# A change to a kernel

A Trainium2 kernel in raw Bass. Each change is traced through the code before it is run; then its result is given, and at the end why.

## The inputs

From the reference program:

~~~python
D_MODEL = 2048
BATCH = 1
SEQ = 256
DEPTH = 1
D_MIX = D_MODEL
HEAD_DIM = 128
ATT_HEADS = (D_MIX // 2) // HEAD_DIM
D_ATT = ATT_HEADS * HEAD_DIM
D_RNN = D_MIX - D_ATT
RNN_BLOCKS = 8
RNN_BLOCK = D_RNN // RNN_BLOCKS
CONV_WIDTH = 4
LRU_C = 8.0
Q_BLOCK = 128
COL_Q = 0
COL_K = COL_Q + D_ATT
COL_V = COL_K + D_ATT
COL_F = COL_V + D_ATT
COL_RX = COL_F + ATT_HEADS
COL_RG = COL_RX + D_RNN
D_IN_PROJ = COL_RG + D_RNN
N_GROUPS = 4
EXPERTS_PER_GROUP = 8
N_EXPERTS = N_GROUPS * EXPERTS_PER_GROUP
TOP_K_INNER = 2
D_EXPERT = D_MODEL // 8
D_PLE = 256
FORGET_BIAS_INIT = 2.0
EPS = 1e-6
N_HEADS_DIFF = 6
N_HEADS_MOBA = 4
N_HEADS_DIL = 6
N_SELF_HEADS = N_HEADS_DIFF + N_HEADS_MOBA + N_HEADS_DIL
W_DIFF = N_HEADS_DIFF * HEAD_DIM
W_MOBA = N_HEADS_MOBA * HEAD_DIM
W_DIL = N_HEADS_DIL * HEAD_DIM
MIX_WIDTH = W_DIFF + W_MOBA + W_DIL
DIFF_QK_DIM = HEAD_DIM // 2
MOBA_BLOCK = 256
MOBA_TOPK = 3
MOBA_Q_CHUNK = 64
DIL_PAIRS = ((128, 1), (512, 4), (2048, 16))
N_MEM = 256
def setup_inputs(seed=0):
    out = dict(first_inputs(seed))
    for name, value in second_inputs(seed + 1).items():
        if name != "x":
            out[name + "_2"] = value
    return out
def setup_inputs(seed=0):
    import zlib
    import numpy as np
    out = dict(_drawn_inputs(seed))
    spreads = {}
    factors = {'mix_norm': 3.053,
     'q_norm': 5.334,
     'k_norm': 5.74,
     'b_rec_gate': 8.0,
     'b_in_gate': 8.0,
     'ple_norm': 8.0,
     'g_mix_2': 3.879,
     'diff_lambda_2': 5.557,
     'diff_subln_2': 6.719,
     'g_cross_2': 8.0,
     'g_mem_2': 8.0,
     'g_ffn_2': 4.649,
     'conv_b_2': 31.081,
     'g_final_2': 7.756}
    for name, (base, spread) in spreads.items():
        noise = np.random.default_rng([zlib.crc32(name.encode()), seed]).standard_normal(out[name].shape)
        drawn = base * np.exp(spread * noise) if base else spread * noise
        out[name] = __import__('jax').numpy.asarray(drawn.astype(out[name].dtype))
    for name, factor in factors.items():
        out[name] = (out[name] * factor).astype(out[name].dtype)
    return out
~~~

## The kernel

This version passes the check below. Parts that the changes do not touch are left out, as marked.

~~~python
import math
from contextlib import ExitStack
import numpy as np
import concourse.bass as bass
from concourse import mybir
F32 = mybir.dt.float32
F32R = mybir.dt.float32r
BF16 = mybir.dt.bfloat16
I32 = mybir.dt.int32
ALU = mybir.AluOpType
ACT = mybir.ActivationFunctionType
AX_X = mybir.AxisListType.X
P = 128
S = 256
# ... lines 15 to 17 left out
HEADS1 = 8
# ... lines 19 to 88 left out
    def at(self, k=0, div=1, mul=1):
        v = (self.n + k) // div * mul
        if self.i is None:
            return v
        assert self.per % div == 0
        turn = self.per // div * mul
        return self.i * turn + (v - self.start * turn)
def program(nc, I, out):
    ctx = ExitStack()
    with ctx:
        def sb(name, shape, dt=F32):
            return ctx.enter_context(nc.sbuf_tensor(name, shape, dt))
        def sem(name):
            return ctx.enter_context(nc.semaphore(name))
# ... lines 103 to 122 left out
        def at(name, kb, shape, dt=F32):
            off = int(kb * 1024)
            assert off + (2 if dt == BF16 else 4) * int(np.prod(shape[1:])) <= size, (name, off, shape, size)
            return nc.alloc_sbuf_tensor_at(name, shape, dt, offset=base + off)
        raw = at("raw", 0, [P, RING, CHUNK])
        wlo = at("wlo", 0, [P, RING, CHUNK], F32R)
        whi = at("whi", 32, [P, RING, CHUNK], F32R)
        mw = at("mw", 0, [P, 2 * RING, CHUNK])
        ring_w = [mw[:, g:g + 4, :] for g in GROUP]
        xhl = at("xhl", 64, [P, 2, KT, S], F32R)
        xh, xl = xhl[:, 0, :, :], xhl[:, 1, :, :]
        xp = at("xp", 64, [P, KT, PACK])
        junk_f = at("junk_f", 66, [P, TT, 1536])
        ring_size = 96 * 1024
        base, size = base + ring_size, size - ring_size
        hs = at("hs", 0, [P, TT, D])
        junk_ra = at("junk_ra", 57, [P, 1536])
        junk_la = at("junk_la", 63, [P, 512])
        junk_lv = at("junk_lv", 47, [P, 512])
        junk_rv = at("junk_rv", 41, [P, 1536])
        diag = at("diag", 91.5, [P, TT, P])
        rowR = at("rowR", 90.125, [P, S])
        qk1 = at("qk1", 0, [P, 16, S])
        sq1 = at("sq1", 16, [P, 16, S])
        v1 = at("v1", 16, [P, TT, 1024])
        rxp = at("rxp", 32, [P, RNN_T, 4 + S])
        a_t = at("a_t", 32, [P, RNN_T, S])
        rxc = at("rxc", 41, [P, RNN_T, S])
        gel = at("gel", 49, [P, RNN_T, S])
        r_t = at("r_t", 57, [P, RNN_T, S])
        i_t = at("i_t", 65, [P, RNN_T, S])
        w_rec = at("w_rec", 73, [P, RNN_T, P])
        w_ing = at("w_ing", 77, [P, RNN_T, P])
# ... lines 156 to 161 stand in the diff
        turn = at("turn", 49, [P, 2, 4, P], F32R)
        inv = at("inv", 53, [P, 512])
        inv_l = at("inv_l", 53, [P, 512], F32R)
        inv_h = at("inv_h", 55, [P, 512], F32R)
        o1 = at("o1", 0, [P, 2, HEADS1, S], F32R)
        rnn_h = at("rnn_h", 32, [P, RNN_T, S], F32R)
        rnn_l = at("rnn_l", 49, [P, RNN_T, S], F32R)
        den = at("den", 76, [P, 2, 512])
        z_f = at("z_f", 69, [8, S])
        z_n = at("z_n", 70, [8, S])
        z_y = at("z_y", 71, [8, S])
        z_z = at("z_z", 72, [8, S])
        z_q = at("z_q", 57, [8, S])
        z_s = at("z_s", 58, [8, S])
        z_1 = at("z_1", 59, [8, S])
        t1 = [at("sneg1", 57, [P, 2, 512]), at("e1", 61, [P, 2, 512]), at("pt1", 65, [P, 2, 512])]
        rt_raw = at("rt_raw", 73, [P, KT * N_ROUTER + 92])
        rt_hi = at("rt_hi", 76, [P, KT * N_ROUTER + 92], F32R)
        rt_lo = at("rt_lo", 79, [P, KT * N_ROUTER + 92], F32R)
        lgT = at("lgT", 16, [P, S])
        lg = at("lg", 17, [P, TT, N_ROUTER])
        comb = at("comb", 18, [P, TT, N_EXPERTS])
        oh1 = at("oh1", 18.5, [P, TT, N_EXPERTS])
        oh2 = at("oh2", 19, [P, TT, N_EXPERTS])
        em = at("em", 19.5, [P, TT, N_EXPERTS])
        key = at("key", 20, [P, TT, N_EXPERTS])
        desc = at("desc", 20.5, [P, TT, N_EXPERTS])
        desc4 = at("desc4", 21, [P, TT, N_GROUPS])
        g_sh = at("g_sh", 21.25, [P, TT, N_GROUPS])
# ... lines 191 to 262 left out
        zero = at("zero", 44, [P, S])
        junk_c = at("junk_c", 48, [P, TT, D])
        FA = FF_T - 2
        ah = at("ah", 0, [P, FA, S], F32R)
        al = at("al", FA, [P, FA, S], F32R)
        gpad = at("gpad", 2 * FA, [P, 2, 2 + S])
        cv = at("cv", 2 * FA + 2.0625, [P, 2, S])
        af = at("af", 2 * FA + 4.0625, [P, 2, S])
        gfin = at("gfin", 2 * FA, [P, D])
        acc = [ctx.enter_context(nc.psum_tensor(f"acc{b}", [P, 1024], F32)) for b in range(2)]
        tp = [ctx.enter_context(nc.psum_tensor(f"tp{b}", [P, 512], F32)) for b in range(2)]
        ps = [ctx.enter_context(nc.psum_tensor(f"ps{b}", [P, 512], F32)) for b in range(2)]
        wide_banks = dict(score=[acc[b][:, k * 512:(k + 1) * 512] for b in range(2) for k in range(2)], probs=tp, outs=ps)
        beside_blocks = dict(score=ps, probs=tp[0:1], outs=tp[1:2])
        frev_d = nc.dram_tensor("frev_d", (N_SELF, 384), F32, kind="Internal").ap()
        skew_d = nc.dram_tensor("skew_d", (N_SELF, P, 384), F32, kind="Internal").ap()
        raw_in = [sem(f"raw_in{r}") for r in range(RING)]
        hi_ready, lo_ready = sem("hi_ready"), sem("lo_ready")
        chunk_used = sem("chunk_used")
        acc_free = [sem(f"acc_free{b}") for b in range(2)]
        act_step, dve_step = sem("act_step"), sem("dve_step")
        x_in = [sem(f"x_in{i}") for i in range(4)]
        vec_in, ident_in = sem("vec_in"), sem("ident_in")
        small_in, lam_in, gates_in, late_in = sem("small_in"), sem("lam_in"), sem("gates_in"), sem("late_in")
        consts = sem("consts")
        n_ss0, n_ss1, n_rms = sem("n_ss0"), sem("n_ss1"), sem("n_rms")
        n_inv, n_diag, n_early = sem("n_inv"), sem("n_diag"), sem("n_early")
        fin_scaled = sem("fin_scaled")
        y_half, w_last = sem("y_half"), sem("w_last")
# ... lines 292 to 297 stand in the diff
        la_ready, a_ready, lru_q, lru_root, gel_ready = (sem(n) for n in
                                                         ("la_ready", "a_ready", "lru_q", "lru_root", "gel_ready"))
        sq_ready, ms_mm, ms_root, qk_ready = sem("sq_ready"), sem("ms_mm"), sem("ms_root"), sem("qk_ready")
        inv_ready, inv_hi, inv_lo, inv_mm = (sem(n) for n in ("inv_ready", "inv_hi", "inv_lo", "inv_mm"))
        rnn_ready, rnn_hi, rnn_lo = sem("rnn_ready"), sem("rnn_hi"), sem("rnn_lo")
        s_mm, s_max, s_exp, p_ready = sem("s_mm"), sem("s_max"), sem("s_exp"), sem("p_ready")
        pt_mm, pt_copy, o_mm, o_hi, o_lo = sem("pt_mm"), sem("pt_copy"), sem("o_mm"), sem("o_hi"), sem("o_lo")
        o_sq = sem("o_sq")
        rt_in, rt_split, rt_mm, rt_copy, rt_tp, rt_read, rt_e = (sem(n) for n in
                                                                 ("rt_in", "rt_split", "rt_mm", "rt_copy", "rt_tp", "rt_read", "rt_e"))
        silu_ready, hid_ready, hid_lo = sem("silu_ready"), sem("hid_ready"), sem("hid_lo")
        moe_in, xh_ready, xl_ready, packed_ready = (sem(n) for n in ("moe_in", "xh_ready", "xl_ready", "packed_ready"))
        taken_ready, rank_mm, slots_ready = sem("taken_ready"), sem("rank_mm"), sem("slots_ready")
        t_done = sem("t_done")
        x_copied = sem("x_copied")
        t_read = [sem(f"t_read{b}") for b in range(3)]
        last_done, last_added = sem("last_done"), sem("last_added")
        w_in_g = [sem(f"w_in_g{r}") for r in range(len(GROUP) + 2)]
        w_used = sem("w_used")
        w_ready, y_hi, y_ready = sem("w_ready"), sem("y_hi"), sem("y_ready")
        ov_list, ov_in, ov_pe, ov_act, ov_dve = (sem(n) for n in ("ov_list", "ov_in", "ov_pe", "ov_act", "ov_dve"))
        p_in, pT_ready, gate_ready = sem("p_in"), sem("pT_ready"), sem("gate_ready")
        half_done = sem("half_done")
        b_mm, b_f, b_out, b_rows, b_in = (sem(n) for n in ("b_mm", "b_f", "b_out", "b_rows", "b_in"))
        mem_in, km_ready, vm_ready, qc_ready = sem("mem_in"), sem("km_ready"), sem("vm_ready"), sem("qc_ready")
        cv_ready, sil2, af_ready, a_hi, a_lo = (sem(n) for n in ("cv_ready", "sil2", "af_ready", "a_hi", "a_lo"))
        rt_pad = sem("rt_pad")
        ple_prod, conv2 = sem("ple_prod"), sem("conv2")
        gf_in, fin_ready, out_done = sem("gf_in"), sem("fin_ready"), sem("out_done")
# ... lines 327 to 494 left out
        def _(pool):
# ... lines 496 to 508 left out
            pool.dma_start(f_raw[:, 0:KT * 8], I["w_f"]).then_inc(late_in, 16)
            pool.dma_start(negsel[:, :, :], I["negsel"]).then_inc(late_in, 16)
            pool.dma_start(causal[:, :], I["causal"]).then_inc(late_in, 16)
# ... lines 512 to 516 left out
            pool.wait_ge(o_lo, HEADS1)
# ... lines 518 to 530 left out
            pool.wait_ge(o_mm, HEADS1 + 1)
# ... lines 532 to 539 left out
        M1 = HEADS1
        M2 = sum(comps2)
        def operands2(u, c):
            q, k = tiles2(u)
            if u < N_DIFF:
                part = slice(64 * c, 64 * c + 64)
                return qk2[part, q, :], qk2[part, k, :]
# ... lines 547 to 554 left out
        AT = [dict(units=HEADS1, comps=[1] * HEADS1, causal=True, m0=0, u0=0, t=t1, held=2, **beside_blocks),
              dict(units=N_SELF, comps=comps2, causal=True, m0=M1, u0=HEADS1, t=t2, held=2, **beside_blocks),
              dict(units=N_MEM_HEADS, comps=[1] * N_MEM_HEADS, causal=False, m0=M1 + M2, u0=HEADS1 + N_SELF, t=t3, held=4,
# ... lines 558 to 585 left out
        def _(pe):
# ... lines 587 to 589 left out
            def three(o, wh, wl, ah_, al_, first, last, weights_stationary):
# ... lines 591 to 593 left out
                for j, (w, a) in enumerate(pairs):
                    lhsT, rhs = (w, a) if weights_stationary else (a, w)
                    mm = pe.matmul(o, lhsT, rhs, start=first and j == 0, stop=last and j == 2, skip_group_check=True)
# ... lines 597 to 608 left out
            def both_terms(out, wh, wl, ahl, k, first, last, tiles):
                for ct in range(tiles):
                    pe.matmul(out(ct).rearrange("p (m n) -> p m n", m=2), wh[:, ct * P:ct * P + P], ahl[:, :, k, :], start=first,
                              stop=False, skip_group_check=True)
                for ct in range(tiles):
                    mm = pe.matmul(out(ct)[:, S:2 * S], wl[:, ct * P:ct * P + P], ahl[:, 0, k, :], start=False, stop=last,
                                   skip_group_check=True)
# ... lines 616 to 684 left out
            def spread_rows():
                pe.wait_ge(n_diag, spreads.n + 1)
                for t in range(TT):
                    mm = pe.matmul(ps[1][:, t * P:t * P + P], mean[:, :], diag[:, t, :], start=True, stop=True,
                                   skip_group_check=True)
                mm.then_inc(n_spread, 1)
                spreads.n += 1
            def run_in(count):
                for _ in range(count):
                    pe.matmul(ps[0][:, 0:P], mean[:, :], mean[:, :], start=True, stop=True, skip_group_check=True)
# ... lines 695 to 724 left out
            def scored(a, s, operands, scores_extra=None):
                A = AT[a]
                for c in range(A["comps"][s]):
# ... lines 728 to 733 left out
                    for t, (c0, c1, _) in enumerate(spans(A)):
                        w = c1 - c0
                        mm = pe.matmul(o[:, c0:c1], q[:, t * P:t * P + P], k[:, 0:w], start=True,
                                       stop=scores_extra is None, skip_group_check=True)
# ... lines 738 to 750 left out
            def valued(a, u, v):
# ... lines 752 to 758 left out
                if A["causal"]:
                    pe.matmul(o[:, 0:S], v(0), pt[:, 0:S], start=True, stop=False, skip_group_check=True)
                    mm = pe.matmul(o[:, P:S], v(1), pt[:, S:S + P], start=False, stop=True, skip_group_check=True)
                else:
                    pe.matmul(o[:, 0:S], v(0), pt[:, 0:S], start=True, stop=False, skip_group_check=True)
                    mm = pe.matmul(o[:, 0:S], v(1), pt[:, S:2 * S], start=False, stop=True, skip_group_check=True)
# ... lines 765 to 789 left out
            for t in range(RNN_T):
                if t >= 2:
                    pe.wait_ge(gate_read, t - 1)
                pe.matmul(ps[t % 2][:, 0:S], w_rec[:, t, :], rxc[:, t, :], start=True, stop=True, skip_group_check=True)
                pe.matmul(ps[t % 2][:, S:2 * S], w_ing[:, t, :], rxc[:, t, :], start=True, stop=True,
                          skip_group_check=True).then_inc(gate_mm, 1)
# ... lines 796 to 804 left out
                           k == 0, k == KT - 1, True)
            mm.then_inc(f_done, 1)
            pe.wait_ge(gate_read, RNN_T)
            def qk_means(b):
                pe.wait_ge(sq_ready, 2 * b + 2)
                for j in range(4):
                    g = 4 * b + j
                    mm = pe.matmul(ps[0][32 * j:32 * j + 32, :], pick[:, 31 - b:63 - b],
                                   sq1[:, 2 * g:2 * g + 2, :].rearrange("p a b -> p (a b)"), start=b == 0, stop=b == 1,
                                   skip_group_check=True)
                if b == 1:
                    mm.then_inc(ms_mm, 1)
            def qk_spread(i):
                if i == 0:
                    pe.wait_ge(inv_lo, 1)
                if i >= 2:
                    pe.wait_ge(qk_ready, i - 1)
                g = QK_ORDER[i]
                pe.matmul(ps[i % 2][:, :], turn[:, g // 4, g % 4, :], inv_h[:, :], start=True, stop=False, skip_group_check=True)
                pe.matmul(ps[i % 2][:, :], turn[:, g // 4, g % 4, :], inv_l[:, :], start=False, stop=True,
                          skip_group_check=True).then_inc(inv_mm, 1)
            def means(c):
                if c in (1, 3):
                    qk_means(c // 2)
            def spreads_on(c):
                if c == 0:
                    qk_spread(0)
                if c < 7:
                    qk_spread(c + 1)
# ... lines 834 to 842 stand in the diff
                    c = rg.n % 4
                    if c == 0:
                        rg_out.append(take())
                    feature_chunk(rg_out[-1], xhl, c)
                    rg.n += 1
            pe.wait_ge(qk_ready, 8)
            attend(0, lambda u, c: (qk1[:, u, :], qk1[:, HEADS1 + u, :]),
                   lambda u: lambda kt: v1[:, kt, u * P:u * P + P], minus_c, rg_blocks)
            def mix1(k):
                if k < HEADS1:
                    return o1[:, 0, k, :], o1[:, 1, k, :]
                return rnn_h[:, k - HEADS1, :], rnn_l[:, k - HEADS1, :]
            def mix1_ready(c):
                if c < HEADS1 // 2:
                    pe.wait_ge(o_lo, 2 * c + 2)
                else:
                    pe.wait_ge(rnn_lo, 1 if c < KT // 2 - 1 else 2)
            added1 = added_before(0)
            def beside_mix(c):
                if c < MADE1:
                    added1(c)
                    norm_step(h, norms.n, c)
            tokens(mix1, before=mix1_ready)
            tokens(mix1)
            tokens(mix1)
            tokens(mix1, before=beside_mix)
            before = leading(h, added1, rows=False, made=MADE1, begin=3)
            pe.wait_ge(rt_split, 1)
            for k in range(KT):
# ... lines 872 to 886 left out
            pe.matmul(ps[0][:, 0:32], tri_b[:, :], taken[:, 0, :], start=True, stop=True, skip_group_check=True)
            pe.matmul(ps[0][:, 32:64], ones_b[:, :], taken[:, 0, :], start=True, stop=False, skip_group_check=True)
            pe.matmul(ps[0][:, 32:64], tri_b[:, :], taken[:, 1, :], start=False, stop=True, skip_group_check=True)
            pe.matmul(ps[0][:, 64:96], ones_b[:, :], taken[:, 0, :], start=True, stop=False, skip_group_check=True)
            pe.matmul(ps[0][:, 64:96], ones_b[:, :], taken[:, 1, :], start=False, stop=True,
                      skip_group_check=True).then_inc(rank_mm, 1)
# ... lines 893 to 901 left out
            def gather(kt):
# ... lines 903 to 905 left out
                for m in range(2 * TT):
                    mm = pe.matmul(o[:, :], x_k[m // TT][:, m % TT, kt, :], g_pack[:, m % TT, :], start=m == 0,
                                   stop=m == 2 * TT - 1, skip_group_check=True)
                mm.then_inc(t_done, 1)
            def scatter(g, k):
# ... lines 911 to 914 left out
                pe.matmul(o[:, :], GT[:, g % 2, q], yh[:, cs], start=True, stop=False, skip_group_check=True)
                pe.matmul(o[:, :], GT[:, g % 2, q], yl[:, cs], start=False, stop=True, skip_group_check=True).then_inc(t_done, 1)
            def transpose(g):
# ... lines 918 to 922 left out
                for t in range(TT):
                    mm = pe.matmul(o[:, S + t * P:S + (t + 1) * P], G[:, t, pair_cols(g)], ident_b[:, :], start=True,
                                   stop=True, skip_group_check=True)
                mm.then_inc(t_done, 1)
            def weights():
                o = use()
                for g in range(PAIRS):
                    for m in range(3 * TT):
                        mm = pe.matmul(o[:, 2 * g:2 * g + 2], G[:, m % TT, pair_cols(g)], c3[:, m // TT, m % TT, 2 * g:2 * g + 2],
                                       start=m == 0, stop=m == 3 * TT - 1, skip_group_check=True)
                mm.then_inc(t_done, 1)
            def gate_up(g, i):
# ... lines 935 to 946 left out
                for k in range(8):
                    for e in range(2):
                        r = slice(64 * e, 64 * e + 64)
                        x_e = xg_turn[g % 2][:, c % 2 * 8 + k, r] if g else xg_first[c % 2][:, k, r]
                        mm = pe.matmul((up_out(g) if c // 2 else ps[0][:, 0:256])[r, :], x_e,
                                       w[:, 2 * e + k // 4, k % 4 * 256:(k % 4 + 1) * 256], start=c % 2 == 0 and k == 0,
                                       stop=c % 2 == 1 and k == 7, skip_group_check=True)
                mm.then_inc(w_used, 1)
            def last_scatter(k):
# ... lines 956 to 962 left out
                pe.matmul(last_sum[k], GT[:, (PAIRS - 1) % 2, q], yh[:, cs], start=True, stop=False, skip_group_check=True)
                pe.matmul(last_sum[k], GT[:, (PAIRS - 1) % 2, q], yl[:, cs], start=False, stop=True,
                          skip_group_check=True).then_inc(last_done, 1)
            def overflow():
                pe.wait_ge(ov_list, 1)
                count = pe.value_load(over_i[0:1, 0:1], min_val=0, max_val=MAX_OVER)
                with pe.If(count > 0):
# ... lines 970 to 978 left out
                    with pe.Fori(0, count) as i:
                        for m in range(4):
                            o = ((ps[0], ps[1]), (acc[1][:, 0:512], acc[1][:, 512:1024]))[m // 2]
                            pe.wait_ge(ov_in, i * OV_IN + (16 * m + 16))
                            for q in range(PACK // P):
                                c = q % 2 * 256 + m % 2 * P
                                for k in range(KT):
                                    mm = pe.matmul(o[q // 2][:, c:c + P], xp[:, k, q * P:(q + 1) * P], ov_w[:, k, :],
                                                   start=k == 0, stop=k == KT - 1, skip_group_check=True)
                            mm.then_inc(ov_pe, 1)
                        pe.wait_ge(ov_dve, i * OV_DVE + 1)
                        for m in range(2):
                            for q in range(PACK // P):
                                mm = pe.matmul(tp[0][:, m * S:(m + 1) * S], ov_hid[:, q, m * P:(m + 1) * P], ov_gt[:, q, :],
                                               start=q == 0, stop=q == PACK // P - 1, skip_group_check=True)
# ... lines 994 to 997 left out
                        for k in range(8):
# ... lines 999 to 1002 left out
                            for m in range(2):
                                mm = pe.matmul(acc[0][:, k % 2 * 512:k % 2 * 512 + 512],
                                               hid_o[:, m * S + k % 2 * P:m * S + k % 2 * P + P],
                                               w2[:, m * 1024 + k // 2 % 2 * 512:m * 1024 + k // 2 % 2 * 512 + 512], start=m == 0, stop=m == 1,
                                               skip_group_check=True)
                            mm.then_inc(ov_pe, 1)
                        pe.wait_ge(ov_dve, i * OV_DVE + OV_DVE)
            def down(g, j):
# ... lines 1011 to 1017 left out
                for c in range(2):
                    if step == N_STEPS - 1 and c == 1:
                        pe.wait_ge(w_last, 32)
                    for b in range(2):
                        for e in range(2):
                            r = slice(64 * e, 64 * e + 64)
                            n5 = slice(b * 512, b * 512 + 512)
                            mm = pe.matmul(acc[c][r, n5], hid_t[:, j, r], w[:, 2 * e + c, n5], start=j == 0, stop=j == 1,
                                           skip_group_check=True)
# ... lines 1027 to 1082 left out
            def mixed_chunk(c):
# ... lines 1084 to 1087 left out
                else:
                    pe.wait_ge(o_lo, HEADS1 + 2 * c + 2)
# ... lines 1090 to 1114 left out
            def beside_heads(s, half):
                g = s - NORM2
                if half == 0 and 0 <= g < N_DIFF // 2:
# ... lines 1118 to 1120 left out
                    pe.matmul(ps[(m + 1) % 2][:, :], mean[:, :], qk2[:, N_DIFF + 2 * g:N_DIFF + 2 * g + 2, :].rearrange("p a b -> p (a b)"),
                              start=True, stop=True, skip_group_check=True).then_inc(ms_mm, 1)
# ... lines 1123 to 1164 left out
            tokens(heads3, 2, lambda c: pe.wait_ge(o_lo, HEADS1 + N_SELF + 2 * c + 2))
# ... lines 1166 to 1187 left out
        def _(act):
# ... lines 1189 to 1193 left out
            def split(k):
# ... lines 1195 to 1200 left out
                act.activation(whi[:, m % RING, :], raw[:, m % RING, :], ACT.Copy).then_inc(hi_ready, 1)
# ... lines 1202 to 1205 left out
            def own(ins):
                ins.then_inc(act_step, 1)
                steps.n += 1
# ... lines 1209 to 1226 left out
            def norm_part(hi, g):
                k = norms.n
                act.wait_ge(n_tp, 8 * k + g + 1)
                for j in range(2):
                    kt = 2 * g + j
                    o = act.activation(hi[:, kt, :], tp[g % 2][:, j * S:(j + 1) * S], ACT.Copy,
# ... lines 1233 to 1261 left out
            def copied(a, u):
# ... lines 1263 to 1268 left out
                act.activation(pt[:, u % A["held"], 0:w], bank(A, "probs", u)[:, 0:w], ACT.Copy).then_inc(pt_copy, 1)
# ... lines 1270 to 1275 left out
                        outputs(s - 3)
                    beside(s, 0)
                    if 1 <= s <= N:
                        copied(a, s - 1)
                    beside(s, 1)
                outputs(N - 1)
            act.wait_ge(consts, 1)
            act.activation(warm[:, :], eps[:, :], ACT.Copy)
            act.wait_ge(vec_in, 16)
            def first_splits(g):
                if g == 1:
                    split(0)
                    split(1)
                elif g in (3, 5):
                    split(g // 2 + 1)
                elif g == 7:
                    consume(1)
            norm_parts(xh, first_splits)
            consume(3)
            for i in range(4):
                act.wait_ge(x_in[i], 32)
            norm_rows(h, hs[:, 0, :])
            consume(4)
            consume(8)
            bl.n += 4
            act.wait_ge(lam_y, 1)
            act.activation(lru_t[:, 1, :], lru_t[:, 0, :], ACT.Exp, scale=-1.0).then_inc(lam_e, 1)
            act.wait_ge(lam_dot, 2)
            act.activation(lam[:, 2:4], lam[:, 0:2], ACT.Exp).then_inc(lam_e, 1)
            act.wait_ge(late_in, 48)
            act.activation(f_hi[:, :], f_raw[:, :], ACT.Copy).then_inc(f_z, 1)
            row_of = ident[:, :].rearrange("p (j r) -> p r j", j=4)[:, 0:2, :].unsqueeze(3).to_broadcast([P, 2, 4, P])
            act.activation(turn[:, :, :, :], row_of, ACT.Copy)
            consume(8)
            for t in range(RNN_T):
                act.wait_ge(gate_mm, t + 1)
                act.activation(r_t[:, t, :], ps[t % 2][:, 0:S], ACT.Sigmoid, bias=col(V_BREC + t))
                act.activation(i_t[:, t, :], ps[t % 2][:, S:2 * S], ACT.Sigmoid, bias=col(V_BIN + t)).then_inc(gate_read, 1)
            def decay(b):
                two_t = slice(2 * b, 2 * b + 2)
                act.wait_ge(la_ready, b + 1)
                act.activation(a_t[:, two_t, :], r_t[:, two_t, :], ACT.Exp, scale=-1.0)
                act.activation(r_t[:, two_t, :], r_t[:, two_t, :], ACT.Tanh).then_inc(a_ready, 1)
            def root(b):
                two_t = slice(2 * b, 2 * b + 2)
                act.wait_ge(lru_q, b + 1)
                act.activation(r_t[:, two_t, :], r_t[:, two_t, :], ACT.Sqrt).then_inc(lru_root, 1)
            def squares(b):
                for c in range(2):
                    act.wait_ge(acc_free[bl.n % 2], bl.n // 2 + 1)
                    bl.n += 1
                act.activation(sq1[:, 4 * b:4 * b + 4, :], qk1[:, 4 * b:4 * b + 4, :], ACT.Square).then_inc(sq_ready, 1)
            act.wait_ge(b_out, 16)
            consume(4)
            squares(0)
            decay(0)
            consume(4)
            root(0)
            decay(1)
            consume(4)
            squares(1)
            root(1)
            consume(4)
            decay(2)
            consume(4)
            squares(2)
            root(2)
            decay(3)
# ... lines 1344 to 1349 stand in the diff
            act.wait_ge(ms_mm, 1)
            act.activation(inv[:, :], ps[0][:, :], ACT.Sqrt, bias=eps[:, 0:1]).then_inc(ms_root, 1)
            consume(2)
            act.wait_ge(inv_ready, 1)
            act.activation(inv_h[:, :], inv[:, :], ACT.Copy).then_inc(inv_hi, 1)
            consume(10)
            bl.n += 2
            def out1(u):
                act.wait_ge(o_mm, u + 1)
                act.activation(o1[:, 0, u, :], bank(AT[0], "outs", u)[:, 0:S], ACT.Copy).then_inc(o_hi, 1)
            def gelu(tiles, blocks):
                for _ in range(blocks):
                    act.wait_ge(acc_free[bl.n % 2], bl.n // 2 + 1)
                    bl.n += 1
                act.activation(gel[:, tiles, :], gel[:, tiles, :], ACT.Gelu_apprx_tanh).then_inc(gel_ready, 1)
            def rg_blocks(s, half):
                consume(FILL1[s] - 1 if half else 1)
                if half and s == HEADS1:
                    gelu(slice(0, 6), 3)
            attend(0, out1, rg_blocks)
            act.wait_ge(rnn_ready, 1)
            act.activation(rnn_h[:, 0:6, :], gel[:, 0:6, :], ACT.Copy).then_inc(rnn_hi, 1)
            gelu(slice(6, 8), 1)
            act.wait_ge(rnn_ready, 2)
            act.activation(rnn_h[:, 6:8, :], gel[:, 6:8, :], ACT.Copy).then_inc(rnn_hi, 1)
            consume(8)
            act.wait_ge(rt_in, 16)
            act.wait_ge(rt_pad, 1)
            act.activation(rt_hi[:, :], rt_raw[:, :], ACT.Copy).then_inc(rt_e, 1)
            consume(8)
            act.wait_ge(p_in, 16)
            act.activation(pT_h[:, :, :], pT[:, :, :], ACT.Copy).then_inc(rt_e, 1)
# ... lines 1382 to 1395 left out
            act.activation(lgT[:, :], ps[0][:, 0:S], ACT.Copy).then_inc(rt_copy, 1)
            def embedded(b):
                act.wait_ge(chunk_used, n.n + 1)
                act.activation(upb[:, :, b * 512:(b + 1) * 512], acc[bl.n % 2][:, :].rearrange("p (t n) -> p t n", t=TT),
                               ACT.Copy).then_inc(acc_free[bl.n % 2], 1)
# ... lines 1401 to 1403 left out
            for half in range(2):
                ks = slice(8 * half, 8 * half + 8)
                for t in range(TT):
                    act.activation(x_hi[:, t, ks, :], h[:, t, :].rearrange("p (q k) -> p k q", k=KT)[:, ks, :], ACT.Copy,
# ... lines 1408 to 1416 left out
            def gathered(kt):
                act.wait_ge(t_done, tu.n + 1)
                b = tu.n % 3
                act.activation(xp[:, kt, :], slots_tp[b][:, :], ACT.Copy, scale=gain_q[:, kt:kt + 1]).then_inc(t_read[b], 1)
                tu.n += 1
            def evict(g):
                act.wait_ge(w_ready, 1)
                act.wait_ge(w_used, STEPS * (g + 1))
                for b in range(2):
                    act.activation(yh[:, b * 1024:(b + 1) * 1024], acc[b][:, :], ACT.Copy,
                                   scale=w_slot[:, g:g + 1]).then_inc(y_hi, 1)
            def transposed(g):
                b = tu.n % 3
                act.wait_ge(t_done, tu.n + 1)
                act.activation(hid_t[:, :, :].rearrange("p a b -> p (a b)"), slots_tp[b][:, 0:S], ACT.Copy).then_inc(hid_lo, 1)
                act.activation(GT[:, g % 2, :], slots_tp[b][:, S:2 * S], ACT.Copy).then_inc(t_read[b], 1)
# ... lines 1433 to 1435 left out
            def copies(dst, first, ks):
                for e in range(2):
                    act.activation(dst[:, :, e * SLOTS:(e + 1) * SLOTS], xp[:, ks, bass.ds(first[e], SLOTS)],
                                   ACT.Copy).then_inc(x_copied, 1)
# ... lines 1440 to 1450 left out
            def overflow():
                act.wait_ge(ov_list, 1)
                count = act.value_load(over_i[0:1, 0:1], min_val=0, max_val=MAX_OVER)
                with act.If(count > 0):
                    after_uses(act, BEFORE_LAST)
                    for k in range(2):
                        act.wait_ge(ov_pe, 1)
                        act.activation(ov_gt[:, 2 * k:2 * k + 2, :].rearrange("p a b -> p (a b)"), tp[k][:, :], ACT.Copy,
# ... lines 1459 to 1485 left out
            def evict_last():
                for k in range(4):
# ... lines 1488 to 1491 left out
                    act.activation(yh[:, k * 512:(k + 1) * 512], acc[k // 2][:, k % 2 * 512:k % 2 * 512 + 512], ACT.Copy,
# ... lines 1493 to 1526 left out
            def out2(u):
                q, k = tiles2(u)
                act.wait_ge(o_mm, HEADS1 + u + 1)
                if u < N_DIFF:
                    act.wait_ge(o_lo, HEADS1 + u + 1)
                    act.activation(qk2[:, k, :], qk2[:, q, :], ACT.Square).then_inc(o_sq, 1)
                else:
                    act.activation(qkr[:, k, :], bank(AT[1], "outs", u)[:, 0:S], ACT.Copy).then_inc(o_hi, 1)
            def beside_heads(s, half):
# ... lines 1536 to 1541 left out
                if half == 0 and 1 <= g <= N_DIFF // 2:
                    act.wait_ge(qk_ready, 8 + g)
                    act.activation(qkr[:, N_DIFF + 2 * g - 2:N_DIFF + 2 * g, :], qk2[:, 2 * g - 2:2 * g, :], ACT.Copy).then_inc(rnn_hi, 1)
# ... lines 1545 to 1558 left out
            def out3(u):
                act.wait_ge(o_mm, HEADS1 + N_SELF + u + 1)
                act.activation(hh_[:, u, :], bank(AT[2], "outs", u)[:, 0:S], ACT.Copy).then_inc(o_hi, 1)
# ... lines 1562 to 1576 left out
            def hidden2(dst, first=False):
# ... lines 1578 to 1590 left out
                act.activation(dst, af[:, :, :], ACT.Copy).then_inc(a_hi, 1)
# ... lines 1592 to 1619 left out
            act.activation(h[:, 1, 0:1536], h[:, 1, 0:1536], ACT.Copy,
                           scale=rstd2[:, (rows.n - 1) % 2, 1:2]).then_inc(fin_scaled, 1)
        @block.vector
        def _(dve):
# ... lines 1624 to 1628 left out
            def split(k):
# ... lines 1630 to 1633 left out
                dve.tensor_tensor(wlo[:, m % RING, :], raw[:, m % RING, :], whi[:, m % RING, :],
                                  ALU.subtract).then_inc(lo_ready, 1)
# ... lines 1636 to 1639 left out
            def own(ins):
                ins.then_inc(dve_step, 1)
                steps.n += 1
            def mine():
                dve.wait_ge(dve_step, steps.at())
# ... lines 1645 to 1695 left out
            def norm_part(hi, lo, g):
                k = norms.n
                dve.wait_ge(n_hi, 8 * k + g + 1)
                for j in range(2):
                    kt = 2 * g + j
                    o = dve.scalar_tensor_tensor(lo[:, kt, :], tp[g % 2][:, j * S:(j + 1) * S],
                                                 col(V_GAIN + k * KT + kt), hi[:, kt, :], ALU.mult, ALU.subtract)
# ... lines 1703 to 1761 left out
                    if s < N and comps[s] == 2:
                        finish(A, s, first[s], e, sneg)
                    if 1 <= s <= N and comps[s - 1] == 1:
                        finish(A, s - 1, first[s - 1], e, sneg)
                    if not late and s >= 2:
                        outputs(s - 2)
                    fill(s)
                if late:
                    outputs(N - 1)
            def finish(A, u, f, e, sneg):
                two_c = A["comps"][u] == 2
                m = A["m0"] + f
                dve.wait_ge(s_exp, m + (2 if two_c else 1))
                for c in range(2 if two_c else 1):
                    own(dve.reciprocal(rsum[:, (m + c) % 2, :], stat[:, (m + c) % 2, 2:4]))
                mine()
                if two_c:
                    own(dve.tensor_scalar(rsum[:, (m + 1) % 2, :], rsum[:, (m + 1) % 2, :], lam[:, 5:6], None, ALU.mult))
                for t, (c0, c1, _) in enumerate(spans(A)):
                    d = e[:, u % A["held"], c0:c1]
                    o = dve.tensor_scalar(d, d, rsum[:, m % 2, t:t + 1], None, ALU.mult)
                    if two_c:
                        own(o)
                if two_c:
                    mine()
                    for t, (c0, c1, _) in enumerate(spans(A)):
                        d = e[:, u % A["held"], c0:c1]
                        o = dve.scalar_tensor_tensor(d, sneg[:, (m + 1) % 2, c0:c1], rsum[:, (m + 1) % 2, t:t + 1], d,
                                                     ALU.mult, ALU.add)
# ... lines 1791 to 1797 stand in the diff
            own(dve.memset(pick[:, 31:32], 1.0 / P))
            dve.memset(f_raw[:, KT * 8:], 0.0).then_inc(consts, 1)
            dve.wait_ge(vec_in, 16)
            def first_splits(g):
                if g == 1:
                    split(0)
                    split(1)
                elif g in (3, 5):
                    split(g // 2 + 1)
                elif g == 7:
                    consume(1)
            norm_parts(xh, xl, first_splits)
            consume(3)
            for i in range(4):
                dve.wait_ge(x_in[i], 32)
            dve.wait_ge(ident_in, 16)
            norm_rows(h, hs[:, 1, :])
            consume(4)
            take_rows()
            dve.wait_ge(lam_in, 16)
            for j in range(2):
                dve.tensor_tensor_reduce(lamj[:, j, :], lamv[:, 2 * j, :], lamv[:, 2 * j + 1, :], 1.0, 0.0, ALU.mult, ALU.add,
                                         lam[:, j:j + 1]).then_inc(lam_dot, 1)
            own(dve.tensor_scalar(lru_t[:, 0, :], col(V_LAM, RNN_T), -1.0, None, ALU.mult))
            mine()
            dve.tensor_tensor(lru_t[:, 0, :], lru_t[:, 0, :], col(V_LAM, RNN_T), ALU.max).then_inc(lam_y, 1)
            def conv(b):
                four = range(4 * b, 4 * b + 4)
                for c in range(2):
                    dve.wait_ge(acc_free[c], bl.n // 2)
# ... lines 1828 to 1859 left out
            own(dve.tensor_tensor(lam[:, 4:5], lam[:, 2:3], lam[:, 3:4], ALU.subtract))
# ... lines 1861 to 1865 left out
            dve.tensor_tensor(f_lo[:, :], f_raw[:, :], f_hi[:, :], ALU.subtract).then_inc(f_split, 1)
# ... lines 1867 to 1901 left out
            one_less(1)
            from_rows(qk1[:, 8:10, :])
            consume(2)
            log_a(2)
            consume(2)
            scan(1)
            one_less(2)
            from_rows(qk1[:, 10:12, :])
            consume(2)
            log_a(3)
            consume(2)
            scan(2)
            from_rows(qk1[:, 12:14, :])
            consume(4)
            one_less(3)
            from_rows(qk1[:, 14:16, :])
            scan(3)
            def values(b):
                dve.wait_ge(chunk_used, n.n)
                dve.tensor_tensor(v1[:, :, b * 512:(b + 1) * 512], acc[bl.n % 2][:, :].rearrange("p (t n) -> p t n", t=TT),
                                  by_token(0, 512), ALU.mult).then_inc(acc_free[bl.n % 2], 1)
                bl.n += 1
            consume(4)
            dve.wait_ge(f_done, 1)
            own(dve.tensor_tensor(z_f[:, :], tp[0][0:8, 0:S], rowR[0:8, :], ALU.mult))
            mine()
            own(dve.tensor_scalar(z_f[:, :], z_f[:, :], vec[0:8, V_BF:V_BF + 1], None, ALU.add))
            mine()
            own(dve.tensor_scalar(z_n[:, :], z_f[:, :], -1.0, None, ALU.mult))
            mine()
# ... lines 1932 to 1941 stand in the diff
            dve.wait_ge(inv_hi, 1)
            dve.tensor_tensor(inv_l[:, :], inv[:, :], inv_h[:, :], ALU.subtract).then_inc(inv_lo, 1)
            consume(3)
            for i, g in enumerate(QK_ORDER):
                if i >= 2:
                    consume(1)
                dve.wait_ge(inv_mm, i + 1)
                two_h = qk1[:, 2 * g:2 * g + 2, :].rearrange("p a b -> p (a b)")
                dve.scalar_tensor_tensor(two_h, two_h, qg[:, 0:1] if g < 4 else col(V_KN), ps[i % 2][:, :],
                                         ALU.mult, ALU.mult).then_inc(qk_ready, 1)
                if i == 1:
                    values(0)
            consume(2)
            values(1)
            def out1(u):
                dve.wait_ge(o_hi, u + 1)
                dve.tensor_tensor(o1[:, 1, u, :], bank(AT[0], "outs", u)[:, 0:S], o1[:, 0, u, :], ALU.subtract).then_inc(o_lo, 1)
            def gated(tiles, part):
                dve.wait_ge(gel_ready, part)
                mine()
                dve.tensor_tensor(gel[:, tiles, :], gel[:, tiles, :], rxc[:, tiles, :], ALU.mult).then_inc(rnn_ready, 1)
            def low(tiles, part):
                dve.wait_ge(rnn_hi, part)
                dve.tensor_tensor(rnn_l[:, tiles, :], gel[:, tiles, :], rnn_h[:, tiles, :], ALU.subtract).then_inc(rnn_lo, 1)
            rg = Count()
            def rg_blocks(s):
                if s in (3, 5, 7):
                    late = n.n % 4
                    n.n -= late
                    from_rows(gel[:, 2 * rg.n:2 * rg.n + 2, :])
# ... lines 1972 to 1974 left out
            dve.wait_ge(late_in, 48)
# ... lines 1976 to 1981 left out
            for b in range(4):
# ... lines 1983 to 1990 left out
                if b == 1:
                    dve.wait_ge(rt_e, 1)
                    dve.tensor_tensor(rt_lo[:, :], rt_raw[:, :], rt_hi[:, :], ALU.subtract).then_inc(rt_split, 1)
                if b == 2:
                    dve.wait_ge(rt_e, 2)
                    dve.tensor_tensor(pT_l[:, :, :], pT[:, :, :], pT_h[:, :, :], ALU.subtract).then_inc(pT_ready, 1)
# ... lines 1997 to 2032 left out
            dve.tensor_tensor(g_sh[:, :, :], gl, per(0, [P, TT, N_GROUPS]), ALU.subtract).then_inc(rt_read, 1)
# ... lines 2034 to 2047 left out
            dve.tensor_tensor(r_s[:, 6, :], r_s[:, 4, :], r_s[:, 2, :], ALU.subtract).then_inc(rt_read, 1)
# ... lines 2049 to 2051 left out
            def low_rows(half):
                ks = slice(8 * half, 8 * half + 8)
                for t in range(TT):
                    dve.wait_ge(xh_ready, TT * half + t + 1)
                    dve.scalar_tensor_tensor(x_lo[:, t, ks, :], h[:, t, :].rearrange("p (q k) -> p k q", k=KT)[:, ks, :],
                                             rstd2[:, 1, t:t + 1], x_hi[:, t, ks, :], ALU.mult, ALU.subtract).then_inc(xl_ready, 1)
# ... lines 2058 to 2066 left out
            own(dve.tensor_tensor(start_e[:, :], until_e[:, :], count_e[:, :], ALU.subtract))
# ... lines 2068 to 2086 left out
            own(dve.tensor_tensor(place[:, :, :], place[:, :, :], window[:, :].unsqueeze(1).to_broadcast(each), ALU.subtract))
# ... lines 2088 to 2111 left out
            own(dve.tensor_tensor(c_rest[:, :, :], comb[:, :, :], c3[:, 0, :, :], ALU.subtract))
# ... lines 2113 to 2115 left out
            own(dve.tensor_tensor(c3[:, 2, :, :], c_rest[:, :, :], c3[:, 1, :, :], ALU.subtract))
# ... lines 2117 to 2161 left out
            def evict(g):
                for b in range(2):
                    dve.wait_ge(y_hi, 2 * g + b + 1)
                    cs = slice(b * 1024, (b + 1) * 1024)
                    dve.scalar_tensor_tensor(yl[:, cs], acc[b][:, :], w_slot[:, g:g + 1], yh[:, cs], ALU.mult,
                                             ALU.subtract).then_inc(y_ready, 1)
# ... lines 2168 to 2210 left out
            def evict_last(first):
                for k in range(first, first + 2):
                    dve.wait_ge(y_hi, 2 * (PAIRS - 1) + k + 1)
                    cs = slice(k * 512, (k + 1) * 512)
                    dve.scalar_tensor_tensor(yl[:, cs], acc[k // 2][:, k % 2 * 512:k % 2 * 512 + 512], w_slot[:, PAIRS - 1:PAIRS],
                                             yh[:, cs], ALU.mult, ALU.subtract).then_inc(y_ready, 1)
# ... lines 2217 to 2287 left out
            def out2(u):
                q, k = tiles2(u)
                o = bank(AT[1], "outs", u)[:, 0:S]
                if u < N_DIFF:
                    dve.wait_ge(o_mm, HEADS1 + u + 1)
                    dve.tensor_copy(qk2[:, q, :], o).then_inc(o_lo, 1)
                else:
                    dve.wait_ge(o_hi, HEADS1 + u - N_DIFF + 1)
                    dve.tensor_tensor(qkr[:, q, :], o, qkr[:, k, :], ALU.subtract).then_inc(o_lo, 1)
# ... lines 2297 to 2303 left out
            def normed_low(g):
                dve.wait_ge(rnn_hi, 2 + g + 1)
                dve.tensor_tensor(qkr[:, 2 * g:2 * g + 2, :], qk2[:, 2 * g:2 * g + 2, :], qkr[:, N_DIFF + 2 * g:N_DIFF + 2 * g + 2, :],
                                  ALU.subtract).then_inc(rnn_lo, 1)
# ... lines 2308 to 2356 left out
            def out3(u):
                dve.wait_ge(o_hi, HEADS1 + N_SELF - N_DIFF + u + 1)
                dve.tensor_tensor(hl_[:, u, :], bank(AT[2], "outs", u)[:, 0:S], hh_[:, u, :], ALU.subtract).then_inc(o_lo, 1)
# ... lines 2360 to 2372 left out
            def hidden2(t0, hi, lo, first=False):
# ... lines 2374 to 2411 left out
                dve.tensor_tensor(lo, af[:, :, :], hi, ALU.subtract).then_inc(a_lo, 1)
# ... lines 2413 to 2459 left out
def _constants():
# ... lines 2461 to 2465 left out
    neg = np.zeros((P, HEADS1, P), np.float32)
    for u in range(HEADS1):
        neg[u, u, :] = -1.0
    c["negsel"] = neg
# ... lines 2470 to 2490 left out
def kernel(**inputs):
# ... lines 2492 to 2500 left out
    forget[:HEADS1, 0] = a["b_forget"][0]
# ... lines 2502 to 2507 left out
    arrays["w_f"] = rows(a["w_in"][0][:, COL_F:COL_F + HEADS1])
# ... lines 2509 to 2519 left out
~~~

## The check

Each version is built for the chip and then run in the instruction-level simulator with its race detector on. The run must end, and the outputs must be finite and agree with the reference within bounds. A version can fail by a data race, a semaphore race, a deadlock, NaN or inf, wrong values, a read of memory that it has not written, or a refusal by the build. The simulator fills memory that was never written with NaN and refuses most reads of bytes that still belong to an earlier tile.

## Change 1, to the kernel above

~~~diff
--- before.py
+++ after.py
@@ -156,6 +156,8 @@
         negsel = at("negsel", 81, [P, HEADS1, P])
         causal = at("causal", 85, [P, S])
         c_cum = at("c_cum", 86, [P, S])
+        negsel_r = at("negsel_r", 77, [P, HEADS1, P], F32R)
+        c_hl = at("c_hl", 91.5, [P, S], F32R)
         f_raw = at("f_raw", 87, [P, KT * 8 + 120])
         f_hi = at("f_hi", 88, [P, KT * 8 + 120], F32R)
         f_lo = at("f_lo", 89, [P, KT * 8 + 120], F32R)
@@ -292,6 +294,7 @@
         n_tp, n_hi, n_lo = sem("n_tp"), sem("n_hi"), sem("n_lo")
         n_spread = sem("n_spread")
         lam_y, lam_dot, lam_e = sem("lam_y"), sem("lam_dot"), sem("lam_e")
+        neg_ready = sem("neg_ready")
         f_split, f_done, f_z, f_y, f_abs, c_ready = (sem(n) for n in
                                                      ("f_split", "f_done", "f_z", "f_y", "f_abs", "c_ready"))
         conv_done, gate_mm, gate_read = sem("conv_done"), sem("gate_mm"), sem("gate_read")
@@ -834,9 +837,9 @@
             tokens(current, before=means)
             tokens(current, before=spreads_on)
             pe.wait_ge(c_ready, 1)
-            pe.wait_ge(late_in, 48)
+            pe.wait_ge(neg_ready, 2)
             def minus_c(u, o, w):
-                return pe.matmul(o, negsel[:, u, :], c_cum[:, 0:w], start=False, stop=True, skip_group_check=True)
+                return pe.matmul(o, negsel_r[0:64, u, :], c_hl[0:64, 0:w], start=False, stop=True, skip_group_check=True)
             rg_out, rg = [], Count()
             def rg_blocks(s, half):
                 for _ in range(FILL1[s] - 1 if half else 1):
@@ -1344,6 +1347,8 @@
             consume(4)
             root(3)
             squares(3)
+            for part in (0, 32):
+                act.activation(negsel_r[part:part + 32, :, :], negsel[0:32, :, :], ACT.Copy).then_inc(neg_ready, 1)
             consume(4)
             act.wait_ge(f_abs, 1)
             act.activation(z_y[:, :], z_n[:, :], ACT.Exp, scale=-1.0).then_inc(f_y, 1)
@@ -1791,7 +1796,6 @@
                 o.then_inc(p_ready, 1)
             own(dve.memset(eps[:, :], EPS))
             own(dve.memset(mean[:, :], 1.0 / P))
-            own(dve.memset(c_cum[:, :], 0.0))
             own(dve.memset(rxp[:, :, 0:4], 0.0))
             own(dve.memset(pick[:, :], 0.0))
             mine()
@@ -1932,10 +1936,15 @@
             dve.tensor_tensor(z_n[:, :], z_n[:, :], z_f[:, :], ALU.max).then_inc(f_abs, 1)
             dve.wait_ge(f_y, 1)
             own(dve.memset(z_1[:, :], 1.0))
+            own(dve.memset(c_hl[:, :].bitcast(F32), 0.0))
             log1p(z_y[:, :], z_z[:, :], z_q[:, :], z_s[:, :], z_n[:, :])
             own(dve.scalar_tensor_tensor(z_f[:, :], z_f[:, :], 0.0, z_n[:, :], ALU.min, ALU.subtract))
             mine()
-            dve.tensor_tensor_scan(c_cum[0:8, :], z_1[:, :], z_f[:, :], 0.0, ALU.mult, ALU.add).then_inc(c_ready, 1)
+            own(dve.tensor_tensor_scan(c_cum[0:8, :], z_1[:, :], z_f[:, :], 0.0, ALU.mult, ALU.add))
+            mine()
+            own(dve.tensor_copy(c_hl[0:8, :], c_cum[0:8, :]))
+            mine()
+            dve.tensor_tensor(c_hl[32:40, :], c_cum[0:8, :], c_hl[0:8, :], ALU.subtract).then_inc(c_ready, 1)
             dve.wait_ge(ms_root, 1)
             dve.reciprocal(inv[:, :], inv[:, :]).then_inc(inv_ready, 1)
             consume(1)
~~~

### Trace

1. The hunks in order.
 - Layout: new F32R tiles `negsel_r` at 77 KB, [P, 8, 128], and `c_hl` at 91.5 KB, [P, 256].
 - Semaphores: one new name, `neg_ready`.
 - PE: the wait on `late_in` becomes a wait on `neg_ready` for 2. `minus_c` now reads `negsel_r[0:64, u, :]` and `c_hl[0:64, 0:w]`, so K = 64.
 - ACT: after `squares(3)`, two copies of `negsel[0:32]` go to partitions 0..31 and 32..63 of `negsel_r`.
 - DVE start: the memset of `c_cum` goes.
 - DVE forget gate: memset of `c_hl`, the scan, a copy into `c_hl[0:8]`, a subtract into `c_hl[32:40]`; `c_ready` moves to the subtract.

2. Space. `negsel_r` is 8·128·4 = 4096 bytes, so 77..81 KB, ending where `negsel` starts (81..85). `c_hl` is 1024 bytes, 91.5..92.5 KB, the same extent as `diag` ([P, 2, 128] F32). No new top is reached, and the assertion in `at` holds wherever it held for `diag`.

3. Who else owns 77..81 KB? Among others `w_ing` (77, RNN_T·128·4 = 4 KB with D_RNN = 1024), `den` (76..80), and later `rt_hi` (from 76) and `rt_lo` (from 79). Can ACT overwrite `w_ing` while PE reads it? The last reader is the gate matmul for t = 7, which carries `.then_inc(gate_mm, 1)`. ACT passed `act.wait_ge(gate_mm, t + 1)` for t = 7 long before `squares(3)`. Closed, and the load of `w_ing` lies before that matmul.

4. Does `den` still live when ACT writes? The instructions that use `den` are left out. Its shape, two slots of 512 = 2·S, fits the two-tile work of `one_less(b)`. ACT runs `root(3)`, which waits `act.wait_ge(lru_q, b + 1)` = 4, before the new copies. On DVE `one_less(3)` is the fourth and last of that series, and the printed `root(b)` waits fit one `lru_q` increment per call. If the last `den` read is at or before that increment, the copies come after it. The exact reader is unseen, so this closes on the order of the printed calls, with a small remainder.

5. Can a later owner overwrite `negsel_r` while the heads still read it? `rt_hi` is written by ACT after `attend(0, out1, rg_blocks)`, and `out1(u)` waits `o_mm` up to 8. PE matmuls complete in program order by the Trainium skill's TensorE page, and all scores of a head precede its value matmul, so every `minus_c` has finished. `rt_lo` follows `rt_hi` through `rt_e`. The pool waits `o_lo` for `HEADS1` before the DMAs that follow. Closed.

6. `c_hl` over `diag`. PE reads `diag` in `spread_rows`, early. DVE waits `f_done` for 1 before the new memset; that increment is on a matmul much later in the PE queue, and matmuls complete in order. So the old read is done. The next `diag` write belongs to a later norm of `h`, after the mix, which needs attention outputs, hence all `minus_c` matmuls finished. `rowR` ends at 91.125 KB and stays clear. Closed.

7. DVE chain. `own(dve.memset(c_hl...))`, then the forget computation, then `own(...z_f...)` and `mine()`, then `own(scan)`, `mine()`, `own(tensor_copy)`, `mine()`, then the subtract. `mine()` waits `dve_step` for all steps counted by `own`. The copy reads `c_cum[0:8]` after the scan has landed; the subtract reads `c_hl[0:8]` after the copy has landed; the memset landed before both. The Trainium skill warns that the drain does not make a same-engine read after write safe, and here a semaphore wait stands between each pair. `c_ready` on the subtract therefore covers all three writers of `c_hl`.

8. Does the matmul read unwritten bytes? `c_hl` partitions 0..63: the memset writes all 128, then rows 0..7 hold the high part and 32..39 the low part; the rest is 0. `negsel_r` 0..63: both ACT copies cover 32 partitions each, all 8 heads, all 128 columns. The source rows 0..31 arrive by DMA in full, with ACT past `act.wait_ge(late_in, 48)`. Every byte is written.

9. Is the removed `c_cum` memset missed? Printed uses now touch `c_cum[0:8]` only, written by the scan over 8 partitions. The old K = 128 read, the one that needed zeros in rows 8..127, is gone. The step count in `mine()` follows `own`, so dropping one `own` shifts nothing.

10. Value. `neg[u, u, :] = -1.0`, copied to rows u and 32 + u. For head u the product is -(hi[u, k] + lo[u, k]), with hi rounded to F32R and lo = c - hi. -1 is exact. That restores the former -c to about the precision of the other hi/lo splits. For t = 0, w = 128 and for t = 1, w = 256, as before, at the same output columns. `start=False, stop=True` follows the `start=True` score matmul over the same columns and quadrants, so it accumulates.

11. Legality. The subtract has both inputs in quadrant 0 and its output at partition 32. The VectorE hang rule speaks of two inputs in different quadrants, which does not occur; an output in another quadrant only makes an instruction held. The ACT copy from partitions 0..31 to 32..63 starts on a quadrant. Both matmul operands start at partition 0, have 64 rows and are F32R. Does the memset through `.bitcast(F32)` break an F32R operand rule? Zero is the same bits in both forms; the Trainium skill does not say how the builder treats such a writer. Remaining risk, not a finding.

12. Waits on PE. `neg_ready` gets exactly two increments, both from ACT, and PE waits for 2, so no other increment can meet it. The dropped `late_in` wait is implied: ACT passed 48 before the copies. `causal` keeps its order: DVE has `dve.wait_ge(late_in, 48)`, and PE gets it through ACT.

13. Deadlock? The ACT copies add no wait and stand before the `f_abs` wait. DVE's extra waits are on its own earlier steps. PE waits for `c_ready` after the token passes, as before, and neither new producer depends on a later PE step. Closed.

14. Weighing. No fault is shown by the printed lines. The riskiest new access is the ACT write of `negsel_r` over `w_ing` and `den`, closed by `act.wait_ge(gate_mm, t + 1)` and by `act.wait_ge(lru_q, b + 1)` in `root(3)`. Residual doubt lies in the unseen `den` reader and the bitcast memset. The forecast is that the version passes.

Verdict before the run: it passes the check (chance of passing: 83 in 100).

### Result

The version passed the check. It also gave the right result on a Trainium2 chip.

## Why change 1 passed

A near version read memory that it had not written, or went out of bounds:

~~~text
RuntimeError: Attempt to read data for sbuf tensor negsel_r_77 (id: 52) accessed memory that's potentially conflicting with
  - negsel_74 (line 126, 
~~~

From that version to this one:

~~~diff
--- before.py
+++ after.py
@@ -157,5 +157,5 @@
         causal = at("causal", 85, [P, S])
         c_cum = at("c_cum", 86, [P, S])
-        negsel_r = at("negsel_r", 81, [P, HEADS1, P], F32R)
+        negsel_r = at("negsel_r", 77, [P, HEADS1, P], F32R)
         c_hl = at("c_hl", 91.5, [P, S], F32R)
         f_raw = at("f_raw", 87, [P, KT * 8 + 120])
@@ -838,6 +838,5 @@
             tokens(current, before=spreads_on)
             pe.wait_ge(c_ready, 1)
-            pe.wait_ge(late_in, 48)
-            pe.wait_ge(neg_ready, 1)
+            pe.wait_ge(neg_ready, 2)
             def minus_c(u, o, w):
                 return pe.matmul(o, negsel_r[0:64, u, :], c_hl[0:64, 0:w], start=False, stop=True, skip_group_check=True)
@@ -1311,5 +1310,4 @@
             row_of = ident[:, :].rearrange("p (j r) -> p r j", j=4)[:, 0:2, :].unsqueeze(3).to_broadcast([P, 2, 4, P])
             act.activation(turn[:, :, :, :], row_of, ACT.Copy)
-            act.activation(negsel_r[32:40, :, :], negsel[0:8, :, :], ACT.Copy).then_inc(neg_ready, 1)
             consume(8)
             for t in range(RNN_T):
@@ -1350,4 +1348,6 @@
             root(3)
             squares(3)
+            for part in (0, 32):
+                act.activation(negsel_r[part:part + 32, :, :], negsel[0:32, :, :], ACT.Copy).then_inc(neg_ready, 1)
             consume(4)
             act.wait_ge(f_abs, 1)
~~~

The easiest break was a read under the name `negsel_r` of bytes that name had not written. The new matmul takes `negsel_r[0:64, u, :]`, so every one of 64 partitions must be written under it. The loop `for part in (0, 32)` copies `negsel[0:32, :, :]` to 0..31 and 32..63, and `pe.wait_ge(neg_ready, 2)` waits for both.

The near version put `negsel_r` at 81 KB, on top of `negsel`, and wrote only `negsel_r[32:40, :, :]`. The other 56 of the 64 rows still belonged to `negsel`; the message names that pair: a read of `negsel_r_77` meets `negsel_74`. The rule comes from the message and the stated check: the simulator refuses most reads of bytes that still belong to an earlier tile, and this matmul's read is one of them. Those rows probably held usable numbers; no chip run of the near version is shown.

Moving to 77 KB brings older owners, `w_ing` (77..81) and `den` (76..80), so the copy also moved after `squares(3)`. ACT has by then passed `act.wait_ge(gate_mm, t + 1)` for t = 7, which ends the reads of `w_ing`. The uses of `den` are left out; the clean run agrees with their being over.

The trace in hindsight. The forecast was right. Step 8 decided it: both copies fill rows 0..63, all 8 heads and 128 columns, and the `c_hl` memset fills the rest around rows 0..7 and 32..39. Steps 2 and 3 add that 77..81 KB stops where `negsel` begins and that `w_ing` is finished. 

Step 4 rested on unseen uses of `den`, step 6 partly on unseen writers of `diag`, and step 10 took widths 128 and 256 from `spans`, which is left out. The result settles, for the simulator, the `den` doubt and the builder's acceptance of the `.bitcast(F32)` memset in step 11. The chip run shows the right result, though a race there may go unseen.

To carry over. When an operand is moved to a new tile name over old bytes, check that every partition the matmul reads was written under that name. Then check that the last reader of the older owners of that address is waited for before the first write.
